# A change to a kernel

A Trainium2 kernel in raw Bass. Each change is traced through the code before it is run; then its result is given, and at the end why.

## The inputs

From the reference program:

~~~python
D_MODEL = 1024
BATCH = 1
SEQ = 512
DEPTH = 2
HEAD_DIM = 64
ROPE_DIMS = HEAD_DIM // 4
ROPE_THETA = 500000.0
Q_BLOCK = 128
CONV_W = 3
CONV_WIDTH = 512
DIFF_HEADS = 4
DIFF_V_DIM = 2 * HEAD_DIM
NSA_HEADS = 8
NSA_GROUPS = 2
NSA_HPG = NSA_HEADS // NSA_GROUPS
CMP_BLOCK = 32
CMP_STRIDE = 16
SEL_BLOCK = 64
SEL_TOPK = 16
N_LOCAL_SEL = 2
WINDOW = 512
PHI_HIDDEN = 128
BRANCH_WIDTH = 512
N_BRANCHES = 3
D_FF = 2816
ALPHA = (2 * DEPTH) ** 0.25
BETA = (8 * DEPTH) ** -0.25
LN_EPS = 1e-5
NEG = -1e30
BIG = 1e30
COL_SIZES = (CONV_WIDTH, CONV_WIDTH, CONV_WIDTH,
             DIFF_HEADS * 2 * HEAD_DIM, DIFF_HEADS * 2 * HEAD_DIM, DIFF_HEADS * DIFF_V_DIM,
             NSA_HEADS * HEAD_DIM, 6 * NSA_GROUPS * HEAD_DIM, N_BRANCHES * NSA_HEADS,
             N_BRANCHES * D_MODEL)
D_IN = sum(COL_SIZES)
SPLIT_POINTS = tuple(int(c) for c in np.cumsum(COL_SIZES)[:-1])
GRID_W = 64
CTX_LEN = 256
EPS = 1e-6
NEG_2 = -1e30
FOURIER_WIDTH = D_MODEL // 2
NA_KH = 8
def setup_inputs(seed=0):
    out = dict(first_inputs(seed))
    for name, value in second_inputs(seed + 1).items():
        if name != "x":
            out[name + "_2"] = value
    return out
def setup_inputs(seed=0):
    import zlib
    import numpy as np
    out = dict(_drawn_inputs(seed))
    spreads = {}
    factors = {'diff_lambda': 6.265,
     'diff_subln': 8.0,
     'nsa_cmp_pos': 7.435,
     'ffn_conv_b': 5.475,
     'ada_b_2': 2.976,
     'norm1_g_2': 8.0,
     'norm2_g_2': 6.324,
     'ev_q_norm_2': 8.0,
     'ev_k_norm_2': 8.0,
     'ev_sink_2': 8.0,
     'od_q_norm_2': 8.0,
     'od_k_norm_2': 8.0,
     'od_rel_bias_2': 25.041}
    for name, (base, spread) in spreads.items():
        noise = np.random.default_rng([zlib.crc32(name.encode()), seed]).standard_normal(out[name].shape)
        drawn = base * np.exp(spread * noise) if base else spread * noise
        out[name] = __import__('jax').numpy.asarray(drawn.astype(out[name].dtype))
    for name, factor in factors.items():
        out[name] = (out[name] * factor).astype(out[name].dtype)
    return out
~~~

## The kernel

This version passes the check below. Parts that the changes do not touch are left out, as marked.

~~~python
import math
from contextlib import ExitStack
import numpy as np
import concourse.bass as bass
from concourse import mybir
F32 = mybir.dt.float32
F32R = mybir.dt.float32r
ALU = mybir.AluOpType
ACT = mybir.ActivationFunctionType
AX = mybir.AxisListType
P = 128
D = 1024
S = 512
C = 256
DEPTH = 2
# ... lines 16 to 24 left out
NCMP = 31
LAM_INIT = [0.8 - 0.6 * math.exp(-0.3 * l) for l in range(DEPTH)]
def panel_plan():
# ... lines 28 to 32 left out
    def add(tag, width, fn):
        plan.append((tag, width, fn))
# ... lines 35 to 43 left out
    for l in range(DEPTH):
        for part, c0 in (("dq", 1536), ("dk", 2048), ("dv", 2560)):
# ... lines 46 to 72 left out
        for br in range(3):
            for mp in range(4):
# ... lines 75 to 79 left out
                c0 = 4376 + br * D + mp * 256
# ... lines 81 to 162 left out
    after = np.where(p[None, :] <= p[:, None], f(0), f(NEG)).astype(f)
# ... lines 164 to 167 left out
    tt = np.arange(S)
# ... lines 169 to 184 left out
        both = np.concatenate([cl[:h + 1], sl[h + 1:]], axis=0) * z
        big.append((name, both.astype(f).reshape(n // P, P, n).transpose(1, 0, 2).reshape(P, -1)))
    return one, two, big
def grid_columns():
    tiles = [np.r_[56:64, 0:8]] + [np.arange(16 * i - 8, 16 * i + 8) for i in (1, 2, 3)]
    p, rows = np.arange(P), np.arange(8)
# ... lines 191 to 195 left out
def grid_bias(rel):
    out = []
    for qr, qc, kr, kc in grid_columns():
        c0 = np.clip(qc - 8, 0, 48)[:, None]
# ... lines 200 to 204 left out
    out, at = {}, 0
# ... lines 206 to 246 left out
        self.free = []
class Ring:
    def __init__(self, banks):
        self.banks = banks
# ... lines 251 to 260 left out
class Lane:
    def __init__(self, sem):
        self.sem = sem
        self.after = {}
    def begin(self, eng):
        self.eng, self.n, self.seen = eng, 0, {}
    def wait_ge(self, sem, value):
        if value > self.seen.get(sem.name, 0):
            self.seen[sem.name] = value
            self.eng.wait_ge(sem, value)
    def inc(self):
        self.n += 1
        return self.sem, 1
    def own(self):
        return self.sem, self.n
BASE = 16512
M0 = 17800
def build(nc, wts, cst1, cst2, big, par, crow, lamb, xin, xT, ctxT, relb, out):
# ... lines 279 to 285 left out
    with ctx:
        def sem(name):
# ... lines 288 to 292 left out
        ps = ctx.enter_context(nc.psum_tensor("ps", [P, 8, 512], F32))
        banks = [Bank(ps[:, b, :]) for b in range(8)]
        lanes = {e: Lane(sem("done_" + e)) for e in ("pe", "act", "dve", "pool")}
        order = []
        def add(kind, **fields):
            u = Rec(fields, kind=kind, id=len(order))
            order.append(u)
            return u
        def PE(u):
            return "pe", u.id
        def ACT_(u):
            return "act", u.id
        def DVE(u):
            return "dve", u.id
        def POOL(u):
            return "pool", u.id
        def now(*which):
            return [(e, len(order) - 1) for e in which or ("pe", "act", "dve", "pool")]
        def at(token, less=0):
            where, n = token
            if where in lanes:
                return lanes[where].sem, lanes[where].after.get(n, 0) - less
            return token
# ... lines 316 to 326 left out
        MOD = buf("mod", [P, DEPTH, 48, 2], o)
# ... lines 328 to 334 left out
        def K2(name):
            a, w = coff2[name]
            return CT2[:, a:a + w]
# ... lines 338 to 340 left out
        s_raw = [sem(f"s_raw{i}") for i in range(NRAW)]
        s_lt = [sem(f"s_lt{i}") for i in range(NLT)]
        s_ct, s_pt, s_out = sem("s_ct"), sem("s_pt"), sem("s_out")
        s_xk = [sem(f"s_x0{k}") for k in range(4)]
        s_xd = sem("s_xd")
        ident = K("ident")
# ... lines 347 to 371 left out
        def step():
            tick[0] += 1
            run_later(turns, 1)
            if lows and lows[0][0] + hook["hold"] <= tick[0]:
                run_later(lows, 1)
            run_later(taps_, 1)
            run_later(blocks, 1)
            run_later(outs, 1)
            run_later(y_halves, 1)
            run_later(small, 4)
            if tick[0] % 3 == 0:
                run_later(light, 1)
            if tick[0] * hook["rate"] // 12 > (tick[0] - 1) * hook["rate"] // 12:
                bg()
# ... lines 386 to 401 left out
        def pump(most=1 << 20):
            for kind in (0, 1):
                bufs, sems_, free = slots[kind]
                while sent[kind] < len(kinds[kind]) and free[sent[kind] % len(bufs)] is not None:
# ... lines 406 to 409 left out
                    add("load", dst=bufs[slot][:, :w], src=src, sem=sems_[slot], free=free[slot])
# ... lines 411 to 415 left out
        def take_up(last):
            while st["split"] <= last and st["split"] < sent[0]:
# ... lines 418 to 425 left out
                def low(r=r, slot=slot, h=h, w=w, hi=hi, came=came, free=free):
                    lo = add("weight_lo", l=WL[h][:, :w], h=WH[h][:, :w], raw=RAW[slot][:, :w], came=came, free=free, hi=ACT_(hi))
                    ready[r] = DVE(lo)
                    slots[0][2][slot] = [ACT_(hi), DVE(lo)]
# ... lines 430 to 433 left out
        def get(tag, k):
# ... lines 435 to 445 left out
            if kind:
# ... lines 447 to 452 left out
                def done(*tok):
                    slots[1][2][slot] = list(tok)
                    pump()
            else:
# ... lines 457 to 463 left out
                def done(*tok):
                    hl_free[h] = list(tok)
                    take_up(st["got"] + 2)
            p.done = done
            return p
        def dense(out_, sh, sl, mh, ml, first, last, end, x, weights=None, free=()):
            return PE(add("dense", out=out_, sh=sh, sl=sl, mh=mh, ml=ml, first=first, last=last, end=end,
                          weights=weights, x=list(x), free=list(free)))
        def split(src, h, l, came, free=()):
            return DVE(add("split", src=src, h=h, l=l, came=list(came), free=[t for t in free if t]))
        def evac(dst, src, came, func=None, scale=1.0, bias=0.0, free=()):
            return ACT_(add("evac", dst=dst, src=src, func=func or ACT.Copy, scale=scale, bias=bias, came=list(came), free=list(free)))
        def of_part(per_k, n0):
            return per_k[n0 >= S] if isinstance(per_k, tuple) else per_k
        def fm_chunk(p, m, nk, xh, xl, ns, ring, x=(), ready_=None):
            res = []
            for n0, n1 in ns:
                b, per_k = ring.next(), of_part(ready_, n0)
                o_ = b.ap[:, 0:n1 - n0]
                for k in range(nk):
                    t = dense(o_, p.h[:, k, m * P:m * P + P], p.l[:, k, m * P:m * P + P], xh[:, k, n0:n1], xl[:, k, n0:n1],
                              k == 0, k == nk - 1, k == nk - 1, (list(x) if k == 0 else []) + ([per_k[k]] if per_k else []),
                              *((p.w, b.free) if k == 0 else ()))
                    step()
                b.w = t
                res.append(b)
            return res, t
        def fm_pair(p, nk, xh, xl, ns, ring, per_k):
            bs = [[ring.next() for _ in ns] for _ in range(2)]
            for y, (n0, n1) in enumerate(ns):
                if y:
                    run_later(turns, force=True)
                for k in range(nk):
                    for m in range(2):
                        b = bs[m][y]
                        b.w = dense(b.ap[:, 0:n1 - n0], p.h[:, k, m * P:m * P + P], p.l[:, k, m * P:m * P + P],
                                    xh[:, k, n0:n1], xl[:, k, n0:n1], k == 0, k == nk - 1, k == nk - 1, [of_part(per_k, n0)[k]],
                                    *((p.w, b.free) if k == 0 else ()))
                        step()
            return bs, b.w
        def both_chunks(p, nk, xh, xl, ns, ring, per_k, first):
            if first:
                rows, t = fm_pair(p, nk, xh, xl, ns, ring, per_k)
                yield from rows
                p.done(t)
                return
            for m in range(2):
                r, t = fm_chunk(p, m, nk, xh, xl, ns, ring, [], per_k)
                yield r
                if m == 1:
                    p.done(t)
        def turn_blocks(b, srcs, came):
            return PE(add("turn_blocks", b=b.ap, srcs=srcs, eye=ident, came=list(came), free=b.free + [tab]))
        stored = [None]
        def fence(*extra, stores=True):
            w = now() + ([stored[0]] if stored[0] and stores else []) + list(extra)
# ... lines 520 to 527 left out
        POOL(add("constants"))
        XHa, XLa = buf("xha", [P, 8, S], M0, F32R), buf("xla", [P, 8, S], M0 + 4096, F32R)
        XHb, XLb = buf("xhb", [P, 8, S], M0 + 8192, F32R), buf("xlb", [P, 8, S], M0 + 12288, F32R)
        XX = buf("xx", [P, 8, S], M0 + 8192)
        XC = buf("xc", [P, 8, C], M0 + 12288)
# ... lines 533 to 535 left out
        for k in range(4):
            add("load", dst=X0[:, 2 * k:2 * k + 2, :], src=xT[2 * k * P:(2 * k + 2) * P, :].rearrange("(k p) t -> p k t", p=P),
                sem=s_xk[k], free=[])
        add("load", dst=CT[:, :], src=cst1, sem=s_ct, free=[])
        add("load", dst=PR[:, :], src=par, sem=s_pt, free=[])
        x_ks, hi, lo = [], [], []
        for k in range(0, 8, 2):
            part = slice(k * 256, k * 256 + 512)
            first = dict(h=WH[0][:, part], raw=RAW[0][:, part], came=(s_raw[0], 16), free=[])
            hi.append(ACT_(add("weight_hi", **first)))
# ... lines 546 to 553 left out
        GR, AT = Ring(banks[0:3]), Ring(banks[5:7])
        FR = Ring(banks[0:7])
# ... lines 556 to 558 left out
        s_cb = sem("s_cb")
        add("load", dst=CB[:, :, :], src=crow.rearrange("p (n k) -> p n k", n=2), sem=s_cb, free=[])
        cb_t = []
        def ada_panel(l, q):
# ... lines 563 to 565 left out
            for n in range(2):
                half = stat()
                for a in range(2):
                    def one_(n=n, a=a, half=half):
                        u = add("ada_row", junk=junk[0], w=p.v[:, 0, a * S:a * S + S], c=CB[:, n, a * S:a * S + S], came=p.w, cs=cb_t[0],
                                to=half if a else Q(("adab", l))[:, q:q + 1], sum=MOD[:, l, q, n:n + 1] if a else half)
# ... lines 572 to 575 left out
        def mix(l):
# ... lines 577 to 586 left out
            NQ = buf(f"nq{l}", [P, 4, S], z0 + 6144)
# ... lines 588 to 591 left out
            KCP = buf(f"kcp{l}", [P, 32], z0 + 10344)
            VCP = buf(f"vcp{l}", [P, P], z0 + 10376)
            PB = buf(f"pb{l}", [P, 2048], z0 + 10504)
            PTB = [buf(f"ptb{l}{i}", [P, 1024], z0 + 12552 + 1024 * i) for i in range(2)]
# ... lines 596 to 604 left out
            s_lam = sem(f"s_lam{l}")
            LB = PB[:, 0:256]
            add("load", dst=LB, src=lamb[l], sem=s_lam, free=fw)
# ... lines 608 to 678 left out
            def second_layer(w_, b, t):
                a = evac(HG[:, w_ * 64:w_ * 64 + 2 * NCMP], b.ap[:, 0:2 * NCMP], [t], ACT.Gelu)
                h_ = [HG[:, w_ * 64 + g * NCMP:w_ * 64 + g * NCMP + NCMP] for g in range(2)]
                if w_ == 0:
                    parts, dst, src = [(b.ap[g * 64:g * 64 + 64, 0:NCMP], Q(("w2k", l)), h_[g]) for g in range(2)], KCP[:, 0:NCMP], b.ap[:, 0:NCMP]
                else:
                    parts, dst, src = [(b.ap[0:NCMP, 64 * g:64 * g + 64], h_[g], Q(("w2v", l))) for g in range(2)], VCP[0:NCMP, :], b.ap[0:NCMP, 0:P]
# ... lines 686 to 692 left out
            SA = banks[3:5]
# ... lines 694 to 715 left out
            def turned(src, n, came):
                j = turn_no[0] % 2
                turn_no[0] += 1
                done, free = [], ptf[j]
# ... lines 720 to 769 left out
            def cmp_item(c):
                z = {}
                def s1():
                    z["e"], w = room(256)
                    p = z["p"] = z["e"].ap[:, 0:8 * NCMP]
                    u = add("cmp_scores", s=ps[:, 3:5, 0:4 * NCMP], p=p, p_free=w, max=stat(8), came=[rt["nq"], cc_t[0]], free=SA[0].free,
                            parts=[(SA[g].ap[:, i * NCMP:i * NCMP + NCMP], NQ[g * 64:g * 64 + 64, c, i * P:i * P + P],
# ... lines 777 to 840 left out
            def gate_rows(p):
# ... lines 842 to 849 left out
                def turn():
                    b2 = GR.next()
                    u = add("gate_turn", out=[b2.ap[:, i * 24:i * 24 + 24] for i in range(4)], g=[g[:, i * P:i * P + P] for i in range(4)],
                            eye=K("ident")[0:24, 0:24], came=a, free=b2.free)
# ... lines 854 to 856 left out
            KC, VC = MG[:, 0, :], MG[:, 1, :]
# ... lines 858 to 928 left out
            def branch(br, y_ks, mw=None):
                for mp in range(4):
                    pg, s_ = get((("mg", br, mp), l), 8), []
# ... lines 932 to 936 left out
                    pb_ = get((("wb", br, mp), l), 4)
# ... lines 938 to 961 left out
        def load_x(l, which, where, xres):
            XT = buf(f"xt{l}{which}", [P, 4, D], where)
            s_res = sem(f"s_res{l}{which}")
            add("load", dst=XT[:, :, :], src=xres.rearrange("(i p) n -> p i n", p=P), sem=s_res,
# ... lines 966 to 968 left out
        def layer_norm(l, which, tag, act_of, a_ks, xres, pieces, xkeep, piece_done=None):
            nonlocal x_ready
            XT, res = xres
# ... lines 972 to 983 left out
            for half in range(2):
                bs = banks[half * 4:half * 4 + 4]
                for q, (k0, k1) in enumerate(pieces):
                    p = get(((tag, half, q), l), k1 - k0)
                    for i in range(4):
                        for k in range(k0, k1):
                            h_, l_ = act_of(k, i)
                            t = dense(bs[i].ap, h_, l_, p.h[:, k - k0, :], p.l[:, k - k0, :], k == 0, k == pieces[-1][1] - 1,
                                      k == k1 - 1, [a_ks[k]], p.w if k == k0 else None, bs[i].free if (q, k) == (0, k0) else ())
                            step()
                        bs[i].w = t
# ... lines 995 to 998 left out
                    if last2 or not half or q < len(pieces) - 1:
                        p.done(t)
# ... lines 1001 to 1005 left out
            def keep_busy(n):
                add("keep_busy", b=banks[7].ap[:, 3 * P:], eye=ident, n=n, free=[])
            def turn_tile(i, ks):
                for k in ks:
                    turned_t[k] = PE(add("ln_turn", out=banks[k].ap[:, i * P:i * P + P], x=XT[:, i, k * P:k * P + P], eye=ident,
                                         came=z_t[i][k // 4], less=int(i < 3 and k < 4), free=banks[k].free + [tab] if i == 0 else [], end=i == 3))
# ... lines 1012 to 1017 left out
            def parts(k):
                b = banks[k]
                return dict(b=b.ap, bias=gb[:, 8 + k:9 + k], scale=gb[:, k:k + 1], came=turned_t[k])
            tt_free = [[], [], []]
            def shift(k):
                j = 1 + k // 2 % 2
                u = add("ln_shift", t=TZ[j], t_free=tt_free[j], **parts(k))
                banks[k].free = [DVE(u)]
            def halves(k):
                if k % 2:
                    j = 1 + k // 2 % 2
                    u = add("ln_halves", t=TZ[j], h=XH[:, k, :], l=XL[:, k, :], came=banks[k].free[0])
                else:
                    j = 0
                    u = add("ln_split", t=TZ[0], t_free=tt_free[0], h=XH[:, k, :], l=XL[:, k, :], **parts(k))
                    banks[k].free = [ACT_(u)]
                x_ks[k] = DVE(u)
                tt_free[j] = [DVE(u)]
            if last2:
                for k in range(8):
                    u = add("ln_last", x=XX[:, k, :], **parts(k))
                    x_ks[k] = ACT_(u)
                    banks[k].free = [ACT_(u)]
                    early["sums"](k, x_ks[k])
            else:
                u = add("ln_first", t=TZ[0], h=XH[:, 0, :], **parts(0))
                banks[0].free = [DVE(u)]
                shift(1)
                x_ks[0] = DVE(add("ln_low", t=TZ[0], h=XH[:, 0, :], l=XL[:, 0, :], came=ACT_(u)))
                tt_free[0] = [x_ks[0]]
                shift(3)
                halves(1)
                for k in range(2, 8, 2):
                    if k < 6:
                        shift(k + 3)
                    else:
                        p.done(t)
                    halves(k)
                    halves(k + 1)
            FR.n = GR.n = 0
            x_ready = x_ks[7]
            if not last2:
                pg, pb_ = get((("lng", which), l), 1), get((("lnb", which), l), 1)
                for i in range(4):
                    def gain(i=i):
                        u = add("ln_gain", x=XT[:, i, :], g=pg.v[:, 0, :], b=pb_.v[:, 0, :], g_t=pg.w, b_t=pb_.w, came=turned_t[7])
                        if i == 3:
                            pg.done(DVE(u))
                            pb_.done(DVE(u))
                            add("load", dst=xkeep.rearrange("(i p) n -> p i n", p=P), src=XT[:, :, :], sem=s_xd, free=[DVE(u)])
                            nxd[0] += 1
                            stored[0] = (s_xd, 16 * nxd[0])
                    later(small, 20 + 16 * i, gain)
        def ffn1(l):
            GH = buf(f"gh{l}", [P, NF, S], M0 + 8192, F32R)
            GL = buf(f"gl{l}", [P, NF, S], M0 + 8192 + NF * S, F32R)
            HA = buf(f"ha{l}", [P, 2, 2, S], M0 + 8192 + 2 * NF * S)
            w = fence(stores=False)
            if l == DEPTH - 1:
                early["tables"](w)
            g_ks = []
            w_, bb = Q(("fcw", l)), Q(("fcb", l))
            ha_free = [now("dve")[0], now("dve")[0]]
            for j in range(NF):
                p = get((("up", j), l), 8)
                for m, r in enumerate(both_chunks(p, 8, XHa, XLa, TOK, FR, x_ks, j == 0)):
# ... lines 1084 to 1092 left out
                       DOWN, xs_dram[1], early["piece"] if l == DEPTH - 1 else None)
        s_ct2, s_big, s_xc = sem("s_ct2"), sem("s_big"), sem("s_xc")
        BT = buf("bt", [P, bw], M0 + 26624)
        HH = buf("hh", [P, 8, 768], M0 + 14336, F32R)
        HL = buf("hl", [P, 8, 768], M0 + 20480, F32R)
        SA = buf("sa", [P, 768], M0 + 32768)
        SQ = [buf("sq0", [P, 768], M0 + 34336), buf("sq1", [P, 768], M0 + 33536)]
        TT = [buf("tt0", [P, 768], M0 + 33536), buf("tt1", [P, 768], M0 + 34336)]
        GM = buf("gm", [P, 8, 2], M0 + 34304)
        BOTH = [(0, S), (S, 768)]
        rs_ap = [None, None]
        sq_free, sa_free, sa_t, sq_t = [[[], []], [[], []]], [[], []], [None, None], [None, None]
        span = ((0, S), (S, 768))
        def square(mc, j, came):
            a, b = span[j]
            dst = SA if mc == 0 else SQ[mc % 2]
            u = ACT_(add("squares", x=(XX, XC)[j][:, mc, :], q=dst[:, a:b], came=came, free=sa_free[j] if mc == 0 else sq_free[j][mc % 2]))
            if mc == 0:
                sa_t[j] = u
            elif mc < 7:
                sa_t[j] = POOL(add("square_add", a=SA[:, a:b], q=dst[:, a:b], came=[u, sa_t[j]]))
                sq_free[j][mc % 2] = [sa_t[j]]
            else:
                sq_t[j] = u
                sq_free[j][1] = []
        def root(j, b):
            a, e = span[j]
            n_ = (e - a) // P
            return mean_root(j, b, PE(add("token_sums", out=b.ap, srcs=[SA[:, a:e], SQ[1][:, a:e]], nb=n_, came=[sa_t[j], sq_t[j]], free=b.free)))
        def mean_root(j, b, u):
            n_ = (4, 2)[j]
            rs_ap[j] = stat(n_)
            u = add("rms_root", rr=stat(n_), rs=rs_ap[j], b=b.ap[:, 0:n_], came=u)
            b.free = [DVE(u)]
            return POOL(u)
        early = {}
        def early_tables(free):
            add("load", dst=CT2[:, P:], src=cst2[:, P:], sem=s_ct2, free=free)
        def early_piece(k1, t):
            if k1 == 18:
                for k in range(8):
                    square(k, 1, (s_xc, 16))
            if k1 == 14:
                add("load", dst=XC[:, :, :], src=ctxT.rearrange("(k p) t -> p k t", p=P), sem=s_xc, free=[t])
        def early_sums(k, came):
            q, b = SQ[k % 2][:, 0:S], banks[0]
            s_ = DVE(add("squares_dve", x=XX[:, k, :], q=q, came=came, free=sq_free[0][k % 2]))
            u = add("early_sums", out=b.ap[0:1, :], src=q, came=s_, free=b.free if k == 0 else [], first=k == 0, last=k == 7)
            sq_free[0][k % 2] = [PE(u)]
            if k == 7:
                row = SA[0:1, 0:S]
                b.free = [evac(row, b.ap[0:1, :], [PE(u)])]
                u = add("row_turn", out=banks[2].ap, row=row, came=b.free[0], free=banks[2].free)
                early["rs"] = mean_root(0, banks[2], PE(u))
                early["rs_ctx"] = root(1, banks[1])
        early.update(tables=early_tables, piece=early_piece, sums=early_sums)
        def second():
            nonlocal tab
            tab, bigw = (s_ct2, 16), (s_big, 16)
            add("load", dst=BT[:, :], src=big, sem=s_big, free=now("pe", "act", "dve"))
            FR = Ring(banks[0:6])
            xr_t = [x_ready]
            rs_t = [early["rs"], early["rs_ctx"]]
            def by_row(t, c0=0, c1=64):
                return t.rearrange("p (r c) -> p c r", r=8)[:, c0:c1, :]
            def by_column(t):
                return t.rearrange("p (c r) -> p c r", r=8)
            def norm(l, which, both, grid=False):
                sh, sc_ = (0, 8) if which == 1 else (24, 32)
                gm = DVE(add("norm_gain", gm=GM, scale=MOD[:, l, sc_:sc_ + 8, :], came=mod_ready[l],
                             g=Q((f"n{which}", l)).rearrange("p (k o) -> p k o", o=1).to_broadcast([P, 8, 2])))
                n = ((0, S), (S, 768))
                td, hs = [None, None], ([], [])
                def scaled(j, k, rb):
                    t, r, b = TT[k % 2], banks[6 + j].ap, n[j][1] - n[j][0]
                    parts = [(t[:, n[j][0]:n[j][1]], (XX, XC)[j][:, k, :], GM[:, k, j:j + 1], r[:, 0:b])]
                    if grid and j == 0:
                        parts = [(by_column(t[:, n0:n1]), by_row(XX[:, k, :], c0, c1), GM[:, k, 0:1], by_row(r, c0, c1))
                                 for n0, n1, c0, c1 in ((0, 64, 56, 64), (64, S, 0, 56))]
                    td[k % 2] = DVE(add("norm_scale", came=[rb, gm], parts=parts))
                    banks[6 + j].free = [td[k % 2]]
                def rows(j, k0, k1, rb):
                    a, b = n[j]
                    for k in range(k0, k1):
                        if k == 0:
                            scaled(j, 0, rb)
                        u = ACT_(add("norm_hi", came=td[k % 2], h=HH[:, k, a:b], t=TT[k % 2][:, a:b], shift=MOD[:, l, sh + k, j:j + 1]))
                        if k < 7:
                            scaled(j, k + 1, rb)
                        hs[j].append(DVE(add("norm_lo", came=u, h=HH[:, k, a:b], l=HL[:, k, a:b], t=TT[k % 2][:, a:b],
                                             shift=MOD[:, l, sh + k, j:j + 1])))
                def diagonal(j):
                    a, b = n[j]
                    w = (b - a) // P
                    return DVE(add("diagonal", d=SA[:, a:b].rearrange("p (k n) -> p k n", k=w), came=rs_t[j], eye=ident.rearrange(
                        "p (o n) -> p o n", o=1).to_broadcast([P, w, P]), r=rs_ap[j].rearrange("p (k o) -> p k o", o=1).to_broadcast([P, w, P])))
                def spread(j, d):
                    a, b = n[j]
                    sa_free[j] = [PE(add("spread", out=banks[6 + j].ap[:, 0:b - a], ones=K2("ones"), d=SA[:, a:b], came=d, free=banks[6 + j].free))]
                    return sa_free[j][0]
                if rs_t[0] is None:
                    rs_t[0] = root(0, banks[6])
                d0 = diagonal(0)
                rb = spread(0, d0)
                rows(0, 0, 2, rb)
                if both:
                    if rs_t[1] is None:
                        rs_t[1] = root(1, banks[7])
                    rows(0, 2, 5, rb)
                    d1 = diagonal(1)
                    rows(0, 5, 8, rb)
                    if grid:
                        rc = []
                        def ctx_row(k):
                            if k == 0:
                                rc.append(spread(1, d1))
                            rows(1, k, k + 1, rc[0])
                        rs_t[:] = [None, None]
                        return hs, ctx_row
                    def ctx_rows():
                        rows(1, 0, 8, spread(1, d1))
                    later(turns, 10, ctx_rows)
                else:
                    rows(0, 2, 8, rb)
                rs_t[:] = [None, None]
                return hs
            def residual(b, mc, j, l, which, sums=True, grid=False):
                g0 = 16 if which == 1 else 40
                gate = MOD[:, l, g0 + mc, j:j + 1]
                u = add("residual", came=b.w, part=(by_column(b.ap), gate, by_row(XX[:, mc, :])) if grid else
                        (b.ap[:, 0:(S, C)[j]], gate, (XX, XC)[j][:, mc, :]))
                b.free = [DVE(u)]
                xr_t[:] = [DVE(u)]
                if sums:
                    square(mc, j, DVE(u))
            def project(p, ms, nk, xh, xl, per_k, l, which, both, sums, grid=False, ring=FR):
                def part(m, j):
                    (b,), t = fm_chunk(p, m, nk, xh, xl, [BOTH[j]], ring, [], per_k)
                    residual(b, ms[m], j, l, which, sums, grid)
# ... lines 1232 to 1235 left out
                for m, j in todo:
                    if both and sums and (ms[m], j) == (7, 1):
                        rs_t[0] = root(0, banks[6])
                    t = part(m, j)
                p.done(t)
            def ffn2(l, ns):
# ... lines 1242 to 1248 left out
                for part, (j0, j1) in enumerate(PARTS):
                    prev = now("pe")[0]
                    g_ks = []
                    for j in range(j0, j1):
                        p = get((("gu", j), l), 8)
                        halves = both_chunks(p, 8, HH, HL, ns, FR, h_ks, j == 0)
# ... lines 1255 to 1264 left out
                    for m in range(8 if part < 2 else 7):
# ... lines 1266 to 1268 left out
                        if part == 2 and l == 1:
                            add("load", dst=out[ms[0] * P:ms[-1] * P + P, :].rearrange("(k p) t -> p k t", p=P),
                                src=XX[:, ms[0]:ms[-1] + 1, :], sem=s_out, free=list(xr_t))
# ... lines 1272 to 1328 left out
            def tm_first(p, h_ks, ring, width=256):
                bs = [ring.next() for _ in range(4)]
# ... lines 1331 to 1339 left out
            def attend(pairs, PB, PTB, sets, turn_banks, stages=((0, 0), (1, 1), (4, 5), (2, 3), (3, 4))):
                SR2, AT2 = Ring(sets), Ring(turn_banks)
                n_ = now()
                pbf, ptf = [list(n_) for _ in PB], [list(n_) for _ in PTB]
                def pair(n, it):
# ... lines 1345 to 1347 left out
                    def s1():
                        b, c1 = SR2.next(), max(w, 512)
                        parts = [[(b.ap[:, g * c1 + o_:g * c1 + o_ + k[g].shape[-1]], it["q"][g], k[g]) for o_, k in it["k"]] for g in range(2)]
# ... lines 1351 to 1366 left out
                    def s2():
                        z["t"] = []
                        free = ptf[jt]
                        for k0 in range(0, 2 * nk, 4):
# ... lines 1371 to 1373 left out
                            dst, src = PTB[jt][:, k0 * P:k1 * P], b.ap[:, 0:(k1 - k0) * P]
# ... lines 1375 to 1381 left out
                    def s3():
                        b, c0 = it["bank"], it["col"]
# ... lines 1384 to 1403 left out
            def even():
# ... lines 1405 to 1445 left out
                def channels(g):
                    y, cs, sn = 1 - g % 2, B("fcs")[:, 0:P], B("fcs")[:, P:2 * P]
                    a_ks[y] = []
                    for n0, n in ((0, 512), (512, 256)):
                        b, x, h = DR.next(), FT[:, g, n0:n0 + n], n // 2
                        for i in range(n // P):
                            parts = [(b.ap[:, i * P:i * P + P], x[:, i * P:i * P + P], cs if i * P < h else sn)]
# ... lines 1453 to 1460 left out
                def tokens(g):
                    y = 1 - g % 2
                    for j, (name, n0, n) in enumerate((("fl", 0, 512), ("fc", 512, 256))):
                        b, f = DR.next(), B(name).rearrange("p (i n) -> p i n", n=n)
                        for i in range(n // P):
                            t = PE(add("dft_tokens", out=b.ap[:, 0:n], came=a_ks[y][j], free=b.free if i == 0 else [],
                                       parts=[(AF[y][:, n0 + i * P:n0 + i * P + P], f[:, i, :], i == 0, (i + 1) * P == n)]))
# ... lines 1468 to 1473 left out
                PTB = [buf(f"ept{i}", [P, 1280], M0 + (6912, 32768)[i]) for i in range(2)]
# ... lines 1475 to 1530 left out
            def odd():
# ... lines 1532 to 1535 left out
                VX = [buf(f"ovx{i}", [P, 4, 256], M0 + 4096 + 1024 * i) for i in range(2)]
                VC = [buf(f"ovc{i}", [P, 2, 256], M0 + 6144 + 512 * i) for i in range(2)]
# ... lines 1538 to 1541 left out
                PTB = [[buf(f"opt{i}{g}", [P, 512], M0 + w) for g, w in enumerate(ws)] for i, ws in enumerate(((7168, 7680), (33024, 34848)))]
                ring, SB, OB, TR = Ring([banks[1], banks[2], banks[0]]), banks[4:6], banks[7], Ring([banks[6], banks[3]])
                s_e = [sem(f"s_e{i}") for i in range(4)]
                e_free, zero_t = [at_norm] * 4, [None]
                def load_bias(h):
                    e_ = E[:, 3 * (h % 4):3 * (h % 4) + 3, :].rearrange("p v n -> p (v n)")
                    add("load", dst=e_, src=relb[h], sem=s_e[h % 4], free=e_free[h % 4])
# ... lines 1549 to 1640 left out
                for g in range(4):
# ... lines 1642 to 1669 left out
                    for i in range(6):
# ... lines 1671 to 1674 left out
                        dst = (VX[g % 2][:, i, :] if i < 4 else VC[g % 2][:, i - 4, :])
# ... lines 1676 to 1708 left out
        def pe_program(T, pe):
            def matmul(*a, **kw):
                return T.matmul(*a, skip_group_check=True, **kw)
            for u in order:
# ... lines 1713 to 1737 left out
                elif kind == "keep_busy":
                    for t in u.free:
                        pe.wait_ge(*at(t))
                    for n in range(u.n):
                        matmul(u.b, u.eye, u.eye, start=True, stop=True)
                elif kind == "block_turn":
# ... lines 1744 to 1747 left out
                    for g in range(2):
                        own, other = slice(g * 64, g * 64 + 64), slice(64 - g * 64, 128 - g * 64)
                        i = T.matmul(u.b[other, :], K("ident")[own, own], u.src[own, :], start=True, stop=True)
# ... lines 1751 to 1759 left out
                elif kind == "phi2":
                    pe.wait_ge(*prm)
                    pe.wait_ge(*at(u.came))
                    for o_, s, m in u.parts:
# ... lines 1764 to 1774 left out
                elif kind == "cmp_scores":
                    for t in u.came + u.free:
                        pe.wait_ge(*at(t))
                    for o_, q, k in u.parts:
                        i = T.matmul(o_, q, k, start=True, stop=True)
                    i.then_inc(*pe.inc())
                elif kind == "cmp_turn":
# ... lines 1782 to 1784 left out
                    for i in range(4):
                        m = T.transpose(u.b[0:NCMP, i * P:i * P + P], u.p[:, i * NCMP:i * NCMP + NCMP], K("ident"))
                    m.then_inc(*pe.inc())
                elif kind == "gate_turn":
# ... lines 1789 to 1792 left out
                    for o_, g in zip(u.out, u.g):
                        i = T.transpose(o_, g, u.eye)
                    i.then_inc(*pe.inc())
                elif kind == "cmp_out":
                    for t in u.came + u.free:
                        pe.wait_ge(*at(t))
                    for o_, v, p in u.parts:
# ... lines 1800 to 1806 left out
                        for g in range(2):
                            i = matmul(u.out[g], u.v[g][k], u.p[g][:, k * P:k * P + P], start=False, stop=u.last and k == u.n - 1)
                    i.then_inc(*pe.inc())
                elif kind == "ln_turn":
                    pe.wait_ge(*at(u.came, u.less))
                    for t in u.free:
                        pe.wait_ge(*at(t))
                    i = T.transpose(u.out, u.x, u.eye)
                    if u.end:
                        i.then_inc(*pe.inc())
                elif kind == "token_sums":
                    for t in u.came + u.free:
                        pe.wait_ge(*at(t))
                    for j in range(u.nb):
                        for y, s in enumerate(u.srcs):
                            i = matmul(u.out[:, j:j + 1], s[:, j * P:j * P + P], ONE, start=y == 0, stop=y == len(u.srcs) - 1)
                    i.then_inc(*pe.inc())
                elif kind == "early_sums":
                    pe.wait_ge(*at(u.came))
                    for t in u.free:
                        pe.wait_ge(*at(t))
                    matmul(u.out, ONE, u.src, start=u.first, stop=u.last).then_inc(*pe.inc())
                elif kind == "row_turn":
                    pe.wait_ge(*at(u.came))
                    for t in u.free:
                        pe.wait_ge(*at(t))
# ... lines 1833 to 1835 left out
                elif kind == "spread":
# ... lines 1837 to 1840 left out
                    T.matmul(u.out, u.ones, u.d, start=True, stop=True).then_inc(*pe.inc())
                elif kind == "dft_channels":
                    for t in u.came + u.free:
                        pe.wait_ge(*at(t))
                    for o_, x, f in u.parts:
                        i = T.matmul(o_, x, f, start=True, stop=True)
                    i.then_inc(*pe.inc())
                elif kind == "dft_tokens":
# ... lines 1849 to 1851 left out
                    for a, f, first, last in u.parts:
                        i = matmul(u.out, a, f, start=first, stop=last)
                    i.then_inc(*pe.inc())
                elif kind == "pair_scores":
                    for t in u.came + u.free:
                        pe.wait_ge(*at(t))
                    for n, group in enumerate(u.groups):
# ... lines 1859 to 1871 left out
        def act_program(A, act):
            for u in order:
# ... lines 1874 to 1884 left out
                elif kind == "evac":
# ... lines 1886 to 1888 left out
                    if u.func == ACT.Copy and u.scale == 1.0:
                        A.activation(u.dst, u.src, ACT.Copy).then_inc(*act.inc())
                    else:
                        act.wait_ge(*prm)
                        A.activation(u.dst, u.src, u.func, scale=u.scale).then_inc(*act.inc())
# ... lines 1894 to 1898 left out
                elif kind == "diff_out":
                    act.wait_ge(*at(PE(u)))
# ... lines 1901 to 1910 left out
                elif kind == "cmp_turn":
                    act.wait_ge(*at(PE(u)))
# ... lines 1913 to 1921 left out
                elif kind == "ln_scale":
                    act.wait_ge(*at(POOL(u)))
# ... lines 1924 to 1965 left out
                elif kind == "norm_hi":
                    act.wait_ge(*at(u.came))
                    act.wait_ge(*act.own())
                    A.activation(u.h, u.t, ACT.Identity, bias=u.shift).then_inc(*act.inc())
# ... lines 1970 to 1975 left out
                elif kind == "pair_scores":
                    for g in range(2):
# ... lines 1978 to 1981 left out
                        if u.sink:
                            act.wait_ge(*prm)
                            act.wait_ge(*act.own())
                            A.activation(u.es[:, g:g + 1], u.sink[g], ACT.Exp, bias=u.nb[:, g:g + 1]).then_inc(*act.inc())
                act.after[u.id] = act.n
        def dve_program(V, dve):
            def tt(o_, a, b, op):
                dve.wait_ge(*dve.own())
                V.tensor_tensor(o_, a, b, op).then_inc(*dve.inc())
# ... lines 1991 to 2005 left out
            for u in order:
# ... lines 2007 to 2013 left out
                elif kind == "split":
                    for t in u.came + u.free:
                        dve.wait_ge(*at(t))
                    dve.wait_ge(*at(ACT_(u)))
# ... lines 2018 to 2029 left out
                elif kind == "rope":
# ... lines 2031 to 2033 left out
                    dve.wait_ge(*at(PE(u)))
# ... lines 2035 to 2065 left out
                elif kind == "cmp_scores":
                    dve.wait_ge(*at(PE(u)))
# ... lines 2068 to 2072 left out
                    tt(both, u.s, K("cneg").rearrange("p (o n) -> p o n", o=1).to_broadcast([P, 2, 4 * NCMP]), ALU.add)
                    top(u.max, each)
                    tt(each, each, u.max.rearrange("p (i o) -> p i o", o=1).to_broadcast([P, 8, NCMP]), ALU.subtract)
                elif kind == "cmp_weights":
# ... lines 2077 to 2083 left out
                    stt(both, K("cneg").rearrange("p (o n) -> p o n", o=1).to_broadcast([P, 2, 4 * NCMP]), -0.5, both,
                        ALU.is_ge, ALU.mult)
                    tt(each, each, u.s.rearrange("p (i o) -> p i o", o=1).to_broadcast([P, 8, NCMP]), ALU.mult)
# ... lines 2087 to 2117 left out
                elif kind == "ln_scale":
# ... lines 2119 to 2121 left out
                    if u.last:
                        dve.wait_ge(*at(POOL(u), 1))
# ... lines 2124 to 2129 left out
                    ts(u.t, u.b, u.scale, u.bias, ALU.mult, ALU.add)
                elif kind == "ln_first":
                    dve.wait_ge(*at(u.came))
                    dve.wait_ge(*prm)
                    ts(u.t, u.b, u.scale, u.bias, ALU.mult, ALU.add)
                elif kind == "ln_low":
                    dve.wait_ge(*at(u.came))
                    tt(u.l, u.t, u.h.bitcast(F32), ALU.subtract)
                elif kind in ("ln_split", "ln_halves"):
                    dve.wait_ge(*at(ACT_(u)))
                    tt(u.l, u.t, u.h.bitcast(F32), ALU.subtract)
                elif kind == "ln_gain":
                    dve.wait_ge(*u.g_t)
                    dve.wait_ge(*at(u.came))
                    tt(u.x, u.x, u.g, ALU.mult)
                    dve.wait_ge(*u.b_t)
                    tt(u.x, u.x, u.b, ALU.add)
                elif kind == "up_conv":
                    dve.wait_ge(*at(ACT_(u)))
                    stt(u.h[:, 1:], u.b[:, 0:S - 1], u.taps[:, 1:2], u.h[:, 1:], ALU.mult, ALU.add)
                    stt(u.h[:, 2:], u.b[:, 0:S - 2], u.taps[:, 0:1], u.h[:, 2:], ALU.mult, ALU.add)
                elif kind == "glu":
                    dve.wait_ge(*at(ACT_(u)))
                    tt(u.a, u.a, u.u, ALU.mult)
                elif kind == "norm_gain":
                    dve.wait_ge(*at(u.came))
                    dve.wait_ge(*prm)
                    stt(u.gm, u.scale, 1.0, u.g, ALU.add, ALU.mult)
# ... lines 2158 to 2160 left out
                elif kind == "diagonal":
                    dve.wait_ge(*at(u.came))
                    tt(u.d, u.eye, u.r, ALU.mult)
# ... lines 2164 to 2168 left out
                elif kind == "norm_scale":
                    for t in u.came:
                        dve.wait_ge(*at(t))
                    for o_, x, g, r in u.parts:
                        stt(o_, x, g, r, ALU.mult, ALU.mult)
                elif kind == "norm_lo":
                    dve.wait_ge(*at(u.came))
                    stt(u.l, u.t, u.shift, u.h.bitcast(F32), ALU.add, ALU.subtract)
# ... lines 2177 to 2190 left out
                elif kind == "head_squares":
                    dve.wait_ge(*at(ACT_(u)))
                    total(u.ss, u.q.rearrange("p (h n) -> p h n", h=u.nh))
                elif kind == "head_scale":
# ... lines 2195 to 2201 left out
                    if u.rope:
# ... lines 2203 to 2206 left out
                        tt(q, v[:, :, :, ::-1, :], sn.to_broadcast([P, u.nh, 2, 2, 16]), ALU.mult)
                        tt(h3(u.u), h3(u.u), u.cs[:, 0:1, :].to_broadcast([P, u.nh, 64]), ALU.mult)
# ... lines 2209 to 2212 left out
                elif kind == "pair_scores":
                    dve.wait_ge(*at(PE(u)))
                    for t in u.plus_t + u.p_free:
                        dve.wait_ge(*at(t))
                    for g in range(2):
                        like = (lambda x: x.rearrange("p (a n) -> p a n", a=2)) if len(u.plus[g].shape) == 3 else (lambda x: x)
                        dve.wait_ge(*dve.own())
                        V.tensor_tensor_reduce(like(u.p[g]), like(u.s[g]), u.plus[g], -1.0, u.least[g], ALU.add, ALU.min,
                                               u.nb[:, g:g + 1]).then_inc(*dve.inc())
# ... lines 2222 to 2230 left out
                elif kind == "evac_dve":
# ... lines 2232 to 2235 left out
                    V.tensor_copy(u.dst, u.src).then_inc(*dve.inc())
                dve.after[u.id] = dve.n
        def pool_program(G, pool):
            def tt(o_, a, b, op):
                pool.wait_ge(*pool.own())
                G.tensor_tensor(o_, a, b, op).then_inc(*pool.inc())
# ... lines 2242 to 2244 left out
            def inv_sqrt(o_, a):
                tt(o_, a, HALF.to_broadcast([P, a.shape[-1]]), ALU.pow)
            for u in order:
# ... lines 2248 to 2265 left out
                elif kind == "diff_out":
                    pool.wait_ge(*at(ACT_(u)))
# ... lines 2268 to 2273 left out
                elif kind == "rotations":
                    pool.wait_ge(*u.tab)
                    pool.wait_ge(*prm)
                    for t in u.came:
                        pool.wait_ge(*at(t))
                    cos, sin = (u.cs.rearrange("p (t s a n) -> p s t a n", t=4, s=2, a=2)[:, i, :, :, :] for i in range(2))
                    for to, g in u.to:
                        c, s_ = (to[:, :, i, :].rearrange("p t (a s n) -> p t a s n", a=2, s=2) for i in range(2))
                        g = g.rearrange("p (o a s n) -> p o a s n", o=1, a=2, s=2)
                        for y in range(2):
                            tt(c[:, :, :, y, :], cos, g[:, :, :, y, :].to_broadcast([P, 4, 2, 16]), ALU.mult)
                            tt(s_[:, :, :, y, :], sin, g[:, :, :, 1 - y, :].to_broadcast([P, 4, 2, 16]), ALU.mult)
                        ts(s_[:, :, :, 0, :], s_[:, :, :, 0, :], -1.0, None, ALU.mult)
                elif kind == "square_add":
                    for t in u.came:
                        pool.wait_ge(*at(t))
                    tt(u.a, u.a, u.q, ALU.add)
                elif kind == "rms_root":
                    pool.wait_ge(*at(DVE(u)))
                    inv_sqrt(u.rs, u.rr)
                elif kind == "head_squares":
                    pool.wait_ge(*at(DVE(u)))
                    ts(u.rr, u.ss, u.by, u.eps, ALU.mult, ALU.add)
                    inv_sqrt(u.rs, u.rr)
                pool.after[u.id] = pool.n
        def sp_program(Y, sp):
            for u in order:
                if u.kind == "load":
                    for t in u.free:
                        sp.wait_ge(*at(t))
                    Y.dma_start(u.dst, u.src).then_inc(u.sem, 16)
            sp.wait_ge(s_xd, 16 * nxd[0])
# ... lines 2306 to 2333 left out
def host_arrays(i):
# ... lines 2335 to 2341 left out
    rb = grid_bias(i["od_rel_bias_2"][0])
    return dict(
# ... lines 2344 to 2347 left out
        lamb=c(np.broadcast_to(i["diff_lambda"][:, [0, 2, 1, 3]].reshape(DEPTH, 1, 256), (DEPTH, P, 256))), xin=c(i["x"][0]), xT=c(i["x"][0].T), ctxT=c(i["ctx_2"][0].T), relb=c(rb))
# ... lines 2349 to 2358 left out
~~~

## The check

Each version is built for the chip and then run in the instruction-level simulator with its race detector on. The run must end, and the outputs must be finite and agree with the reference within bounds. A version can fail by a data race, a semaphore race, a deadlock, NaN or inf, wrong values, a read of memory that it has not written, or a refusal by the build. The simulator fills memory that was never written with NaN and refuses most reads of bytes that still belong to an earlier tile. The race detector takes semaphore waits and drains, with what follows from them, as order. Queue order serves between TensorE's matmuls and transposes, except in the row-tile case below; on another engine it does not order a compute instruction's write after an earlier compute instruction's read, whatever the distance. It also counts as data races, when nothing orders them, two engines on one PSUM bank and 32-partition quadrant, reads included; two matmuls from different row tiles of one tiling mode into one bank and quadrant; and two Pool instructions in which different Q7 cores both read or both write the same 16 partitions, the cores being counted from each operand's start partition. A wait on an engine's compute instruction covers its earlier compute instructions. Most reads of SBUF or PSUM bytes last written under another tensor's name are refused, padding included.

## Change 1, to the kernel above

~~~diff
--- before.py
+++ after.py
@@ -488,12 +488,24 @@
                 b.w = t
                 res.append(b)
             return res, t
+        row_parts = []
         def fm_pair(p, nk, xh, xl, ns, ring, per_k):
             bs = [[ring.next() for _ in ns] for _ in range(2)]
+            parts, row_parts[:] = list(row_parts), []
             for y, (n0, n1) in enumerate(ns):
                 if y:
                     run_later(turns, force=True)
                 for k in range(nk):
+                    if (y, k) == (0, 0):
+                        for c0, c1, t in parts:
+                            for m in range(2):
+                                b = bs[m][0]
+                                dense(b.ap[:, c0:c1], p.h[:, 0, m * P:m * P + P], p.l[:, 0, m * P:m * P + P], xh[:, 0, c0:c1], xl[:, 0, c0:c1],
+                                      True, False, False, [t], *((p.w, b.free) if c0 == 0 else ()))
+                                if c0:
+                                    step()
+                        if parts:
+                            continue
                     for m in range(2):
                         b = bs[m][y]
                         b.w = dense(b.ap[:, 0:n1 - n0], p.h[:, k, m * P:m * P + P], p.l[:, k, m * P:m * P + P],
@@ -1101,7 +1113,7 @@
         GM = buf("gm", [P, 8, 2], M0 + 34304)
         BOTH = [(0, S), (S, 768)]
         rs_ap = [None, None]
-        sq_free, sa_free, sa_t, sq_t = [[[], []], [[], []]], [[], []], [None, None], [None, None]
+        sq_free, sa_free, sa_t, s6_t, sq_t = [[[], []], [[], []]], [[], []], [None, None], [None, None], [None, None]
         span = ((0, S), (S, 768))
         def square(mc, j, came):
             a, b = span[j]
@@ -1109,16 +1121,19 @@
             u = ACT_(add("squares", x=(XX, XC)[j][:, mc, :], q=dst[:, a:b], came=came, free=sa_free[j] if mc == 0 else sq_free[j][mc % 2]))
             if mc == 0:
                 sa_t[j] = u
+            elif mc == 6:
+                s6_t[j] = u
             elif mc < 7:
                 sa_t[j] = POOL(add("square_add", a=SA[:, a:b], q=dst[:, a:b], came=[u, sa_t[j]]))
                 sq_free[j][mc % 2] = [sa_t[j]]
             else:
                 sq_t[j] = u
-                sq_free[j][1] = []
         def root(j, b):
             a, e = span[j]
             n_ = (e - a) // P
-            return mean_root(j, b, PE(add("token_sums", out=b.ap, srcs=[SA[:, a:e], SQ[1][:, a:e]], nb=n_, came=[sa_t[j], sq_t[j]], free=b.free)))
+            u = add("token_sums", out=b.ap, srcs=[SA[:, a:e], SQ[0][:, a:e], SQ[1][:, a:e]], nb=n_, came=[sa_t[j], s6_t[j], sq_t[j]], free=b.free)
+            sq_free[j] = [[PE(u)], [PE(u)]]
+            return mean_root(j, b, PE(u))
         def mean_root(j, b, u):
             n_ = (4, 2)[j]
             rs_ap[j] = stat(n_)
@@ -1181,7 +1196,22 @@
                             scaled(j, k + 1, rb)
                         hs[j].append(DVE(add("norm_lo", came=u, h=HH[:, k, a:b], l=HL[:, k, a:b], t=TT[k % 2][:, a:b],
                                              shift=MOD[:, l, sh + k, j:j + 1])))
-                def diagonal(j):
+                def half_row(c0, d):
+                    r = banks[6].ap[:, c0:c0 + 256]
+                    t = PE(add("spread", out=r, ones=K2("ones"), d=SA[:, c0:c0 + 256], came=d, free=banks[6].free if c0 == 0 else []))
+                    u = DVE(add("norm_scale", came=[t, gm], parts=[(TT[0][:, c0:c0 + 256], XX[:, 0, c0:c0 + 256], GM[:, 0, 0:1], r)]))
+                    row_parts.append((c0, c0 + 256, ACT_(add("norm_hi", came=u, h=HH[:, 0, c0:c0 + 256], t=TT[0][:, c0:c0 + 256], shift=MOD[:, l, sh, 0:1]))))
+                    td[0], sa_free[0], banks[6].free = u, [t], [u]
+                    return t
+                def half_low(y):
+                    c0, c1, u = row_parts[y]
+                    u = DVE(add("norm_lo", came=u, h=HH[:, 0, c0:c1], l=HL[:, 0, c0:c1], t=TT[0][:, c0:c1], shift=MOD[:, l, sh, 0:1]))
+                    row_parts[y] = (c0, c1, u)
+                    return u
+                def diagonal(j, c0=0, c1=S):
+                    if j == 0 and (c0, c1) != (0, S):
+                        return DVE(add("diagonal", d=SA[:, c0:c1].rearrange("p (k n) -> p k n", k=2), came=rs_t[0], eye=ident.rearrange(
+                            "p (o n) -> p o n", o=1).to_broadcast([P, 2, P]), r=rs_ap[0][:, c0 // P:c1 // P].rearrange("p (k o) -> p k o", o=1).to_broadcast([P, 2, P])))
                     a, b = n[j]
                     w = (b - a) // P
                     return DVE(add("diagonal", d=SA[:, a:b].rearrange("p (k n) -> p k n", k=w), came=rs_t[j], eye=ident.rearrange(
@@ -1192,9 +1222,17 @@
                     return sa_free[j][0]
                 if rs_t[0] is None:
                     rs_t[0] = root(0, banks[6])
-                d0 = diagonal(0)
-                rb = spread(0, d0)
-                rows(0, 0, 2, rb)
+                if grid:
+                    rb = spread(0, diagonal(0))
+                    rows(0, 0, 2, rb)
+                else:
+                    ds = [diagonal(0, c0, c0 + 256) for c0 in (0, 256)]
+                    half_row(0, ds[0])
+                    rb = half_row(256, ds[1])
+                    half_low(0)
+                    hs[0].append(half_low(1))
+                    scaled(0, 1, rb)
+                    rows(0, 1, 2, rb)
                 if both:
                     if rs_t[1] is None:
                         rs_t[1] = root(1, banks[7])
@@ -1815,10 +1853,11 @@
                     if u.end:
                         i.then_inc(*pe.inc())
                 elif kind == "token_sums":
-                    for t in u.came + u.free:
+                    for t in u.free:
                         pe.wait_ge(*at(t))
-                    for j in range(u.nb):
-                        for y, s in enumerate(u.srcs):
+                    for y, s in enumerate(u.srcs):
+                        pe.wait_ge(*at(u.came[y]))
+                        for j in range(u.nb):
                             i = matmul(u.out[:, j:j + 1], s[:, j * P:j * P + P], ONE, start=y == 0, stop=y == len(u.srcs) - 1)
                     i.then_inc(*pe.inc())
                 elif kind == "early_sums":
~~~

### Trace

1. The hunks in order.
 - `fm_pair` takes `row_parts` and, for (y, k) = (0, 0), issues `dense` per half row (columns 0:256, then 256:512) into `bs[m][0]`, each half with first=True.
 - `s6_t` is new. Square 6 stays in SQ[0] and is no longer added into SA.
 - `root` now passes three sources (SA, SQ[0], SQ[1]) and sets `sq_free[j]` to the PE token.
 - `half_row`, `half_low` and a half-width `diagonal` are added. They touch SA, bank 6, TT[0], HH and HL row 0.
 - The `norm` prologue uses them when `grid` is false.
 - The PE program for `token_sums` swaps its loops: source outer, column inner, with a wait per source.

2. Squares, j=1. mc=0 writes SA. mc=1..5 go through SQ[1], SQ[0], SQ[1], SQ[0], SQ[1], each added on Pool. mc=6 writes SQ[0] with `free=sq_free[j][0]`, which is the add of mc=4. mc=7 writes SQ[1] after the add of mc=5. Does anything read SQ[0] too early? `pe.wait_ge(*at(u.came[y]))` waits on `sa_t`, `s6_t` and `sq_t` before the source each one covers. `sa_t` is the add of mc=5, and its wait covers the earlier adds. The next writers of SQ wait on PE(u). The order on these buffers holds.

3. TT[0] shares its base 33536 with sq1, and TT[1] shares 34336 with sq0, which is now also a source of `token_sums`. Can DVE write TT[1] before PE has read SQ[0]? `rms_root` waits on the PE unit, Pool computes `rs` after DVE, and `diagonal` waits on `rs_t`. Every `norm_scale` follows a spread that waits on a diagonal. The reuse is ordered by that chain.

4. `token_sums` with nb=4 and the three sources, by the written bits. Previously column j finished all its sources before column j+1 started. Now y=0 runs j=0,1,2,3, each with `start=y == 0`, that is True.
 The Trainium skill's PSUM page says a first matmul clears the bits of the whole 2 KiB bank on the quadrants it writes, and a matmul without that flag overwrites where the bit is clear.
 - After (0,0) the bit of column 0 is set. (0,1) clears it and sets column 1. After (0,3) only column 3 has its bit set.
 - y=1, j=0: start=False, bit clear, so SQ[0]'s sum overwrites SA's sum. Columns 1 and 2 go the same way, while column 3 adds.
 - y=2: every bit is set, so all columns add.
 Columns 0..2 therefore lose squares 0..5. For nb=2, as in `root(1, banks[1])`, column 0 loses them. `skip_group_check=True` is passed, so that check is switched off here. The mean squares come out far too small, finite and wrong. This is a value fault.

5. `half_row`. Calls: `ds = [diagonal(0,0,256), diagonal(0,256,512)]`, then `half_row(0, ds[0])`, then `half_row(256, ds[1])`. Resulting unit order: diagonal A, diagonal B, spread A, norm_scale A, norm_hi A, spread B, norm_scale B, norm_hi B.
 - Spread A: PE writes bank 6 columns 0:256 and waits on diagonal A and `banks[6].free`.
 - norm_scale A: DVE waits on `came=[t, gm]`, t being spread A, then reads bank 6 columns 0:256 on all 128 partitions.
 - Spread B: PE writes bank 6 columns 256:512 with `came=d` (diagonal B) and `free=banks[6].free if c0 == 0 else []`, that is [].

6. Does anything order spread B after norm_scale A's read? Spread A set `banks[6].free = [u]` with u = norm_scale A, but the expression drops it for c0=256. Diagonal B comes before norm_scale A on DVE, so its token says nothing about norm_scale A. In the other direction, norm_scale A waits on spread A only, and spread B follows spread A on PE. No wait joins the two.
 The columns are disjoint, but both accesses are in bank 6 on all four quadrants. The PSUM page says collisions go by bank and quadrant, not by address, and the check counts two engines on one bank and quadrant as a data race. The opening lines of the PE `spread` branch are left out. The unit itself carries only `came` and `free`, neither of which names norm_scale A. This is a race, not closed by any printed line.

7. Is that path reached? `grid` defaults to False and the prologue's else branch runs for every non-grid norm. `rs_t[0]` is set from `early["rs"]` for the first norm of the second block, so no j=0 root is needed for it. The half-row code needs no particular data.

8. The rest of the prologue. norm_hi A waits on norm_scale A and writes HH columns 0:256. `half_low(0)` waits on norm_hi A and `half_low(1)` on norm_hi B. `scaled(0, 1, rb)` has rb = spread B and writes TT[1]. `sa_free[0]` = [t] ends as spread B, which covers spread A. The operands are ordinary: [P,2,P] for the diagonal against `rs_ap[0][:, 0:2]` broadcast. No fault here.

9. Half-row `dense`. For m=0, (c0=0) is given first=True into columns 0:256, then (c0=256) first=True into columns 256:512 of the same bank. If `first` becomes the start flag, the second clears the bits of the first half, and k=1 over the full width overwrites columns 0:256, losing k=0. The `dense` branch of the PE program is left out, so this stays probable only. It would be a second fault.

10. Ranking. The value fault of step 4 shows only when outputs are compared at the end. The bank 6 conflict of step 6 stands on every schedule, since no wait orders PE's spread B and DVE's norm_scale A, and the race detector meets it during the run. `root(1, banks[1])` may yield wrong sums before that, but they are finite and do not stop the run. The forecast is a data race on PSUM bank 6 in the first non-grid norm, with wrong values behind it.

Verdict before the run: it fails with a data race (chance of passing: 2 in 100).

### Result

The version failed with a data race.

~~~text
PsumBankConflict: PSUM bank conflict (core 0): DVE READ(ps) and the earlier PE WRITE(ps) both use PSUM bank 6, partitions 0-31, and nothing orders them: the earlier instruction is PE instruction #8714 and engine DVE is only synchronized with PE instructions through #8713.
Prior Instruction I-10663 :  PE Matmult wait:S[done_dve]>=1954 out=[dt.float32@ps_set+3328:[[4096, 128], [1, 256]]] in=[dt.float32@sa_75_set+256:[[768, 128], [1, 256]], dt.float32@ct2_58_set+128:[[1536, 128], [1, 128]]] start_tensor_calc=True stop_tensor_calc=True tile_size=(128, 128) tile_position=(0, 0)  update:S[done_pe]++1
Current Instruction I-30419 : DVE TensorScalarPtr wait:S[done_dve]>=1954 out=[dt.float32@tt0_78_set:[[768, 128], [1, 256]]] in=[dt.float32@xx_67_set:[[4096, 128], [1, 256]], dt.float32@gm_80_set:[[16, 128], [1, 1]], dt.float32@ps_set+3072:[[4096, 128], [1, 256]]] op0=AluOpType.mult reverse0=False op1=AluOpType.mult reverse1=False apply_transpose=False is_tensor_scalar_addr=False is_scalar_tensor_tensor=True is_tensor_tensor_scan=False negate_second_output=False  update:S[done_dve]++1
~~~

## Trying a fix

Step 6 found it: PE #8714, spread B, writes `ps`+3328; DVE, synchronized through #8713, reads `ps`+3072, both in bank 6. Spread B must wait for norm_scale A. Another bank would break `scaled`. Step 4's start flags, and likely step 9's, need one clear per bank.

~~~diff
--- before.py
+++ after.py
@@ -502,5 +502,5 @@
                                 b = bs[m][0]
                                 dense(b.ap[:, c0:c1], p.h[:, 0, m * P:m * P + P], p.l[:, 0, m * P:m * P + P], xh[:, 0, c0:c1], xl[:, 0, c0:c1],
-                                      True, False, False, [t], *((p.w, b.free) if c0 == 0 else ()))
+                                      c0 == 0, False, False, [t], *((p.w, b.free) if c0 == 0 else ()))
                                 if c0:
                                     step()
@@ -1199,5 +1199,5 @@
                 def half_row(c0, d):
                     r = banks[6].ap[:, c0:c0 + 256]
-                    t = PE(add("spread", out=r, ones=K2("ones"), d=SA[:, c0:c0 + 256], came=d, free=banks[6].free if c0 == 0 else []))
+                    t = PE(add("spread", out=r, ones=K2("ones"), d=SA[:, c0:c0 + 256], came=d, free=banks[6].free))
                     u = DVE(add("norm_scale", came=[t, gm], parts=[(TT[0][:, c0:c0 + 256], XX[:, 0, c0:c0 + 256], GM[:, 0, 0:1], r)]))
                     row_parts.append((c0, c0 + 256, ACT_(add("norm_hi", came=u, h=HH[:, 0, c0:c0 + 256], t=TT[0][:, c0:c0 + 256], shift=MOD[:, l, sh, 0:1]))))
@@ -1859,5 +1859,5 @@
                         pe.wait_ge(*at(u.came[y]))
                         for j in range(u.nb):
-                            i = matmul(u.out[:, j:j + 1], s[:, j * P:j * P + P], ONE, start=y == 0, stop=y == len(u.srcs) - 1)
+                            i = matmul(u.out[:, j:j + 1], s[:, j * P:j * P + P], ONE, start=(y, j) == (0, 0), stop=y == len(u.srcs) - 1)
                     i.then_inc(*pe.inc())
                 elif kind == "early_sums":
~~~

For the second half `banks[6].free` names norm_scale A, so spread B starts after that read; norm_scale A needs only spread A, so no cycle arises. One start per bank lets later columns overwrite clear bits and then add. The risks are the left-out `dense` branch, which may treat `first` differently, and a consumer of a non-grid norm other than `fm_pair`, which would leave `row_parts` stale. A pass is more likely than not. Chance of passing: 74 in 100.

The patched version passed the check.

The pass confirms that the `banks[6].free` edit cures the race: spread B now waits for norm_scale A. It gives up only the overlap of those two; the half rows stay. The two start-flag edits were not run alone, so the pass does not prove either; the `dense` one rests on a left-out branch, as does the `spread` branch's wait on `free`. The patched version was not run on a chip.

## Why change 1 failed

The rule that decides is the check's and that of the Trainium skill's PSUM page: two engines conflict by bank and 32-partition quadrant, so disjoint columns do not help. Before the change one spread filled columns 0:512, every `norm_scale` read followed it, and `free=banks[6 + j].free` was always passed.

A chip would be harmed if the two overlapped: the page measures `PSUM_COLLISION` and wrong reads for a TensorE write beside a VectorE read.

The trace in hindsight. The forecast was right. Steps 5 and 6 decided it: they give the unit order, the dropped token and the bank rule.

Step 3 leaned on the DVE half of `rms_root`, which is left out, and step 9 on the left-out `dense` branch.

The first run stopped at the race, so the `token_sums` overwrite of step 4 was never seen by itself. By the printed loop and the PSUM page it holds. The patched version keeps the swapped loops and the half-row `dense` calls, and sets the start flag once per bank in `token_sums` and passes `c0 == 0` as `first` in `dense`. Its pass agrees with steps 4 and 9 but does not show that either fault would have failed the check.

To carry over. When one PSUM write is split into column halves within one bank so that a reader on another engine can start early, check that the second half's write waits for the first half's read, because the conflict is by bank and quadrant.
